# A change to a kernel

A Trainium2 kernel in Tile. Each change is traced through the code before it is run; then its result is given, and at the end why.

## The reference

~~~python
import jax, jax.numpy as jnp
from jax import lax
import numpy as np
D_MODEL = 1024
BATCH = 1
SEQ = 1024
DEPTH = 2
N_MIXERS = 2
N_MLA = (DEPTH + 1) // 2
N_SGU = DEPTH // 2
BRANCH_W = 2 * D_MODEL
MLA_HEADS = 16
NOPE_DIM = 128
ROPE_DIM = 64
V_DIM = BRANCH_W // MLA_HEADS
Q_LORA = 384
KV_LORA = 256
ROPE_THETA = 10000.0
Q_BLOCK = 128
ATTN_SCALE = (NOPE_DIM + ROPE_DIM) ** -0.5
MLA_IN_W = Q_LORA + KV_LORA + ROPE_DIM + BRANCH_W
CHUNK = 128
SGU_GROUPS = 16
SGU_GW = BRANCH_W // SGU_GROUPS
SGU_IN_W = 3 * BRANCH_W
EPS = 1e-6
LN_EPS = 1e-5
kernel_name = "hybrid_mla_chunked_sgu_trunk"
def rms_norm(x, g):
    xf = x.astype(jnp.float32)
    y = xf * lax.rsqrt(jnp.mean(xf * xf, axis=-1, keepdims=True) + EPS)
    return (y * g.astype(jnp.float32)).astype(x.dtype)
def layer_norm(x, g, b):
    xf = x.astype(jnp.float32)
    mu = jnp.mean(xf, axis=-1, keepdims=True)
    var = jnp.mean(jnp.square(xf - mu), axis=-1, keepdims=True)
    y = (xf - mu) * lax.rsqrt(var + LN_EPS)
    return (y * g.astype(jnp.float32) + b.astype(jnp.float32)).astype(x.dtype)
def rope_tables(positions, dtype):
    inv_freq = 1.0 / (ROPE_THETA ** (jnp.arange(0, ROPE_DIM, 2, dtype=jnp.float32) / ROPE_DIM))
    ang = positions.astype(jnp.float32)[..., None] * inv_freq
    return jnp.cos(ang).astype(dtype), jnp.sin(ang).astype(dtype)
def apply_rope(x, cos, sin):
    x1, x2 = jnp.split(x, 2, axis=-1)
    return jnp.concatenate([x1 * cos - x2 * sin, x2 * cos + x1 * sin], axis=-1)
def mla_branch(xn, w_in, q_norm_g, kv_norm_g, w_uq, w_ukv, cos, sin):
    B, S, _ = xn.shape
    h = xn @ w_in
    c_q, c_kv, k_r, gate = jnp.split(h, [Q_LORA, Q_LORA + KV_LORA, Q_LORA + KV_LORA + ROPE_DIM], axis=-1)
    c_q = rms_norm(c_q, q_norm_g)
    c_kv = rms_norm(c_kv, kv_norm_g)
    q = (c_q @ w_uq).reshape(B, S, MLA_HEADS, NOPE_DIM + ROPE_DIM)
    q_nope = q[..., :NOPE_DIM]
    q_rope = apply_rope(q[..., NOPE_DIM:], cos[:, :, None, :], sin[:, :, None, :])
    kv = (c_kv @ w_ukv).reshape(B, S, MLA_HEADS, NOPE_DIM + V_DIM)
    k_nope = kv[..., :NOPE_DIM]
    v = kv[..., NOPE_DIM:]
    k_rope = apply_rope(k_r, cos, sin)
    nb = S // Q_BLOCK
    qn_b = q_nope.reshape(B, nb, Q_BLOCK, MLA_HEADS, NOPE_DIM).transpose(1, 0, 2, 3, 4)
    qr_b = q_rope.reshape(B, nb, Q_BLOCK, MLA_HEADS, ROPE_DIM).transpose(1, 0, 2, 3, 4)
    k_pos = jnp.arange(S)
    neg = jnp.finfo(jnp.float32).min
    def attend(args):
        qn, qr, bi = args
        s = (jnp.einsum('bqhd,bkhd->bhqk', qn, k_nope, preferred_element_type=jnp.float32)
             + jnp.einsum('bqhr,bkr->bhqk', qr, k_rope, preferred_element_type=jnp.float32)) * ATTN_SCALE
        q_pos = bi * Q_BLOCK + jnp.arange(Q_BLOCK)
        causal = k_pos[None, :] <= q_pos[:, None]
        p = jax.nn.softmax(jnp.where(causal, s, neg), axis=-1).astype(v.dtype)
        return jnp.einsum('bhqk,bkhd->bqhd', p, v)
    o = lax.map(attend, (qn_b, qr_b, jnp.arange(nb)))
    o = o.transpose(1, 0, 2, 3, 4).reshape(B, S, MLA_HEADS * V_DIM)
    return o * jax.nn.silu(gate)
def sgu_branch(xn, w_in, ln_g, ln_b, w_s, b_s):
    B, S, _ = xn.shape
    u, v, gate = jnp.split(xn @ w_in, 3, axis=-1)
    u = jax.nn.gelu(u, approximate=False)
    v = layer_norm(jax.nn.gelu(v, approximate=False), ln_g, ln_b)
    vb = v.reshape(B, S // CHUNK, CHUNK, SGU_GROUPS, SGU_GW)
    tri = jnp.tril(jnp.ones((CHUNK, CHUNK), dtype=bool))
    w = jnp.where(tri[None], w_s, 0).astype(v.dtype)
    sv = jnp.einsum('gts,bcsgd->bctgd', w, vb) + b_s.T[None, None, :, :, None].astype(v.dtype)
    return u * sv.reshape(B, S, BRANCH_W) * jax.nn.silu(gate)
def setup_inputs(seed: int = 0) -> dict:
    key = jax.random.key(seed)
    ks = jax.random.split(key, 20)
    f32 = jnp.float32
    nrm = lambda k, shape, fan_in: jax.random.normal(k, shape, f32) * (fan_in ** -0.5)
    gain = lambda k, shape: 1.0 + 0.01 * jax.random.normal(k, shape, f32)
    x = jax.random.normal(ks[0], (BATCH, SEQ, D_MODEL), f32)
    positions = jnp.broadcast_to(jnp.arange(SEQ, dtype=jnp.int32)[None, :], (BATCH, SEQ))
    return {
        "x": x,
        "positions": positions,
        "norm_g": gain(ks[1], (DEPTH, D_MODEL)),
        "final_g": gain(ks[2], (D_MODEL,)),
        "mla_w_in": nrm(ks[3], (N_MLA, D_MODEL, MLA_IN_W), D_MODEL),
        "mla_q_norm_g": gain(ks[4], (N_MLA, Q_LORA)),
        "mla_kv_norm_g": gain(ks[5], (N_MLA, KV_LORA)),
        "mla_w_uq": nrm(ks[6], (N_MLA, Q_LORA, MLA_HEADS * (NOPE_DIM + ROPE_DIM)), Q_LORA),
        "mla_w_ukv": nrm(ks[7], (N_MLA, KV_LORA, MLA_HEADS * (NOPE_DIM + V_DIM)), KV_LORA),
        "mla_w_o": nrm(ks[8], (N_MLA, BRANCH_W, D_MODEL), BRANCH_W),
        "sgu_w_in": nrm(ks[9], (N_SGU, D_MODEL, SGU_IN_W), D_MODEL),
        "sgu_ln_g": gain(ks[10], (N_SGU, BRANCH_W)),
        "sgu_ln_b": 0.01 * jax.random.normal(ks[11], (N_SGU, BRANCH_W), f32),
        "sgu_w_s": nrm(ks[12], (N_SGU, SGU_GROUPS, CHUNK, CHUNK), CHUNK),
        "sgu_b_s": gain(ks[13], (N_SGU, SGU_GROUPS, CHUNK)),
        "sgu_w_o": nrm(ks[14], (N_SGU, BRANCH_W, D_MODEL), BRANCH_W),
    }
def reference(x, positions, norm_g, final_g, mla_w_in, mla_q_norm_g, mla_kv_norm_g,
              mla_w_uq, mla_w_ukv, mla_w_o, sgu_w_in, sgu_ln_g, sgu_ln_b, sgu_w_s,
              sgu_b_s, sgu_w_o):
    cos, sin = rope_tables(positions, x.dtype)
    for i in range(DEPTH):
        xn = rms_norm(x, norm_g[i])
        j = i // N_MIXERS
        if i % N_MIXERS == 0:
            y = mla_branch(xn, mla_w_in[j], mla_q_norm_g[j], mla_kv_norm_g[j],
                           mla_w_uq[j], mla_w_ukv[j], cos, sin) @ mla_w_o[j]
        else:
            y = sgu_branch(xn, sgu_w_in[j], sgu_ln_g[j], sgu_ln_b[j],
                           sgu_w_s[j], sgu_b_s[j]) @ sgu_w_o[j]
        x = x + y
    return rms_norm(x, final_g)
_first_inputs = setup_inputs
def setup_inputs(seed=0):
    import zlib
    import numpy as np
    out = dict(_first_inputs(seed))
    spreads = {}
    factors = {'norm_g': 7.552,
     'final_g': 5.565,
     'mla_q_norm_g': 8.0,
     'mla_kv_norm_g': 8.0,
     'sgu_ln_g': 8.0,
     'sgu_ln_b': 8.0,
     'sgu_b_s': 8.0}
    for name, (base, spread) in spreads.items():
        noise = np.random.default_rng([zlib.crc32(name.encode()), seed]).standard_normal(out[name].shape)
        drawn = base * np.exp(spread * noise) if base else spread * noise
        out[name] = __import__('jax').numpy.asarray(drawn.astype(out[name].dtype))
    for name, factor in factors.items():
        out[name] = (out[name] * factor).astype(out[name].dtype)
    return out
_narrow_inputs = setup_inputs
def setup_inputs(seed=0):
    out = dict(_narrow_inputs(seed))
    wider = {'final_g': 6.26, 'sgu_ln_g': 11.66, 'sgu_ln_b': 11.72, 'sgu_b_s': 7.76}
    for name, times in wider.items():
        mean = out[name].mean()
        out[name] = (mean + times * (out[name] - mean)).astype(out[name].dtype)
    return out
_drawn_inputs = setup_inputs
def setup_inputs(seed=0):
    import zlib
    import numpy as np
    out = dict(_drawn_inputs(seed))
    spreads = {}
    factors = {}
    for name, (base, spread) in spreads.items():
        noise = np.random.default_rng([zlib.crc32(name.encode()), seed]).standard_normal(out[name].shape)
        drawn = base * np.exp(spread * noise) if base else spread * noise
        out[name] = __import__('jax').numpy.asarray(drawn.astype(out[name].dtype))
    for name, factor in factors.items():
        out[name] = (out[name] * factor).astype(out[name].dtype)
    return out
~~~

## The kernel

This version passes the check below. Parts that the changes do not touch are left out, as marked.

~~~python
from contextlib import ExitStack, contextmanager
import numpy as np
import concourse.bacc as bacc
import concourse.bass as bass
import concourse.tile as tile
from concourse import mybir
from concourse.bass_utils import run_bass_kernel_spmd
from concourse.masks import make_identity
F32 = mybir.dt.float32
F32R = mybir.dt.float32r
I32 = mybir.dt.int32
AF = mybir.ActivationFunctionType
ALU = mybir.AluOpType
AX = mybir.AxisListType
PSUM = bass.MemoryType.PSUM
DRAM = bass.MemoryType.DRAM
P = 128
S = 1024
D = 1024
KT = D // P
NT = S // P
HALF = 512
# ... lines 23 to 54 left out
class Builder:
    def __init__(self, ctx, tc, a):
# ... lines 57 to 59 left out
        self.wp = ctx.enter_context(tc.tile_pool(name="wp", reuse_waits="tile", bufs=4))
        self.dr = ctx.enter_context(tc.tile_pool(name="dr", bufs=1, space=DRAM))
        self.xp = ctx.enter_context(tc.tile_pool(name="xp", reuse_waits="tile", bufs=1))
# ... lines 63 to 76 left out
    def nm(self, s):
        self.n += 1
        return f"{s}_{self.n}"
# ... lines 80 to 85 left out
        h, l = (self.wp.tile([P, 1024], F32R, tag=z, name=self.nm(z)) for z in ("wh", "wl"))
# ... lines 87 to 125 left out
    def token_sums(self, out, *tots):
        for t in range(out.shape[-1]):
            for i, tot in enumerate(tots):
                mm = self.nc.tensor.matmul(
                    out[:, t:t + 1], tot[:, t * P:(t + 1) * P], self.ones[:, :1],
                    start=i == 0, stop=i == len(tots) - 1,
                )
                if t == i == 0:
                    self.tc.keep_in_program_order(mm)
    def share(self, outs, r):
        d = self.dr.tile([r.shape[-1], P], F32, name=self.nm("share"))
        self.nc.sync.dma_start(d.rearrange("t p -> p t"), r)
        row = d.rearrange("(o t) p -> o (t p)", o=1)
        for i, out in enumerate(outs):
            w = out.shape[-1]
            self.nc.sync.dma_start(out, row[:, i * w:(i + 1) * w].partition_broadcast(P))
# ... lines 142 to 157 left out
    def rope_tables(self, pool, dr):
        nc, a = self.nc, self.a
        W = S // 4
# ... lines 161 to 166 left out
        def t(dt=F32):
            n[0] += 1
            return pool.tile([P, W], dt, name=f"rt{n[0]}", tag="rt", bufs=4)
# ... lines 170 to 173 left out
        ah = pool.tile([P, W], F32R, name="ah")
        v.tensor_copy(ah, ang)
        ah = ah.bitcast(F32)
        al = pool.tile([P, W], F32, name="al")
        v.tensor_tensor(al, ang, ah, op=ALU.subtract)
        acc = pool.tile([P, W], F32, name="turn")
        v.tensor_scalar(acc, ah, IW45, None, op0=ALU.mult)
        v.scalar_tensor_tensor(acc, al, IW34, acc, op0=ALU.mult, op1=ALU.add)
        for src, w in ((ah, IW3), (al, IW2), (al, IW1), (ah, IW2), (ah, IW1)):
# ... lines 183 to 186 left out
            v.tensor_tensor(acc, acc, p, op=ALU.add)
        outs = []
        for shift, scale in ((0.25, TWO_PI_LO), (0.0, TWO_PI_LO), (0.0, -TWO_PI_LO)):
            u, m, o = t(), t(), t()
            v.tensor_scalar(u, acc, shift, None, op0=ALU.add)
            v.tensor_scalar(m, u, MAGIC, None, op0=ALU.add)
# ... lines 193 to 195 left out
            d = dr.tile([4, 32, W], F32, name=self.nm("tabd"))
# ... lines 197 to 206 left out
    def rope(self, out, pss, tab, pool, scale=None):
        nc = self.nc
        raw = pool.tile([P, S], F32, tag="raw", name=self.nm("raw"), bufs=1)
        sw = pool.tile([P, S], F32, tag="sw", name=self.nm("sw"), bufs=1)
        for h, ps in enumerate(pss):
            c = slice(h * HALF, (h + 1) * HALF)
            if scale is None:
                nc.scalar.activation(raw[:, c], ps, AF.Copy)
            else:
                nc.vector.tensor_tensor(raw[:, c], ps, scale[:, c], op=ALU.mult)
                ps = raw[:, c]
            nc.vector.tensor_tensor(out[:, c], ps, tab[0][:, c], op=ALU.mult)
        for b in range(4):
            nc.sync.dma_start(sw[32 * b:32 * b + 32], raw[32 * (b ^ 1):32 * (b ^ 1) + 32])
        nc.gpsimd.tensor_tensor(sw, sw, tab[1], op=ALU.mult)
        nc.gpsimd.tensor_tensor(out, out, sw, op=ALU.add)
    def proj_t(self, wh, wl, xh, xl, nk, h, ps, col=0):
        b = ps.tile([P, HALF], F32, tag="g", name=self.nm("pj"))
        c = slice(h * HALF, (h + 1) * HALF)
        for k in range(nk):
            w = slice(col, col + P)
            self.mm3(b, wh[:, k, w], wl[:, k, w], xh[:, k, c], xl[:, k, c], k == 0, k == nk - 1)
        return b
    def latents(self, xnh, xnl, cq, ckv, rb, ps, lp):
        nc, a, v = self.nc, self.a, self.nc.vector
        halves = [slice(h * HALF, (h + 1) * HALF) for h in range(2)]
        raw = [lp.tile([P, S], F32, name=f"raw{m}") for m in range(5)]
        tot = {}
        def square(g, h, src):
# ... lines 236 to 238 left out
            else:
                sq = lp.tile([P, HALF], F32, tag="sq", name=self.nm("sq"), bufs=2)
                nc.scalar.activation(sq, src, AF.Square)
                v.tensor_tensor(tot[g, h], tot[g, h], sq, op=ALU.add)
        def take(m, h, b):
            v.tensor_copy(raw[m][:, halves[h]], b)
            square("q" if m < 3 else "kv", h, b)
        def sums(g):
            b = ps.tile([P, HALF], F32, tag="g", name=self.nm("ssq"))[:, :NT]
            for h in range(2):
                self.token_sums(b[:, 4 * h:4 * h + 4], tot[g, h])
            return b
        def col(s):
            return lp.tile([P, NT], F32, tag="col", name=self.nm(s), bufs=4)
        def scale_x():
            r = self.r0 = lp.tile([P, NT], F32, name="r0")
            self.rstd(r, sums("x"), 1.0 / D, EPS)
            self.share([rb], r)
        def finish(g):
            nk, m0, (ch, cl) = {"q": (3, 0, cq), "kv": (2, 3, ckv)}[g]
            t = col("t")
            v.tensor_tensor(t, sums(g), self.r0, op=ALU.mult)
            v.tensor_tensor(t, t, self.r0, op=ALU.mult)
            self.rstd(t, t, 1.0 / (nk * P), EPS)
            nc.gpsimd.tensor_tensor(t, t, self.r0, op=ALU.mult)
            b = [lp.tile([P, HALF], F32, tag="tot", name=self.nm("rq"), bufs=4) for _ in range(2)]
            self.share(b, t)
            def rest():
                for h, c in enumerate(halves):
                    for m in range(nk):
                        x = raw[m0 + m][:, c]
                        v.scalar_tensor_tensor(
                            x, x, self.lg[:, m0 + m:m0 + m + 1], b[h], op0=ALU.mult, op1=ALU.mult
                        )
                        self.split(ch[:, m, c], cl[:, m, c], x, nc.gpsimd)
            return rest
        acc = {(m, h): ps.tile([P, HALF], F32, tag="g", name=self.nm("pq")) for m in range(3) for h in range(2)}
        for k in range(KT):
            if k == 0:
                nc.sync.dma_start(self.x[0][:, :HALF], a["x"][0][:, :HALF])
            if k % 2 == 0:
                wh, wl = self.weights(a["w_cq"][k // 2], [P, 768], v if k == 0 else None, step=384)
# ... lines 281 to 288 left out
            for c in halves if k < 2 else [slice(0, S)]:
                x, hi, lo = self.x[k][:, c], xnh[:, k, c], xnl[:, k, c]
                nc.scalar.activation(hi, x, AF.Copy, scale=g)
                v.scalar_tensor_tensor(lo, x, g, hi.bitcast(F32), op0=ALU.mult, op1=ALU.subtract)
            for h, c in enumerate(halves):
                for m in range(3):
                    w = slice((k % 2) * 384 + m * P, (k % 2) * 384 + (m + 1) * P)
                    self.mm3(acc[m, h], wh[:, w], wl[:, w], xnh[:, k, c], xnl[:, k, c], k == 0, k == KT - 1)
            for j in (k - 2,) if k < KT - 1 else range(k - 2, KT):
# ... lines 298 to 303 left out
        load = lambda i: self.weights(a["w_lat"][i], [P, KT, P])
        proj = lambda w, h: self.proj_t(*w, xnh, xnl, KT, h, ps)
        w3, w4 = load(0), load(1)
        take(3, 0, proj(w3, 0))
        scale_x()
        fin = finish("q")
        take(3, 1, proj(w3, 1))
        take(4, 0, proj(w4, 0))
        w5 = load(2)
# ... lines 313 to 315 left out
        fin = finish("kv")
# ... lines 317 to 319 left out
    def mla(self):
# ... lines 321 to 324 left out
        with ExitStack() as st:
# ... lines 326 to 332 left out
            with ExitStack() as s2:
                ps = s2.enter_context(tc.tile_pool(name="ps_a", reuse_waits="tile", bufs=8, space=PSUM))
                xnp = s2.enter_context(tc.tile_pool(name="xn", reuse_waits="tile", bufs=1))
                xnh = xnp.tile([P, KT, S], F32R, name="xnh")
                xnl = xnp.tile([P, KT, S], F32R, name="xnl")
                rb = xnp.tile([P, S], F32, name="rb")
                with tc.tile_pool(name="lat", reuse_waits="tile", bufs=1) as lp:
                    kr_ps = self.latents(xnh, xnl, cq, ckv, rb, ps, lp)
                with tc.tile_pool(name="gt", reuse_waits="tile", bufs=2) as gp:
                    tab = [gp.tile([P, S], F32, name=f"tab{i}", bufs=1) for i in range(2)]
                    with tc.tile_pool(name="rt", reuse_waits="tile", bufs=1) as rp:
                        self.load_tables(tab, self.rope_tables(rp, self.dr))
# ... lines 345 to 348 left out
                    def query_rope(p):
                        wh, wl = self.weights(a["w_qr"][p], [P, 3, P])
                        pss = [self.proj_t(wh, wl, *cq, 3, h, ps) for h in range(2)]
# ... lines 352 to 354 left out
                    for m in range(NH):
                        wh, wl = self.weights(a["w_gate"][m], [P, KT, P])
                        g = gp.tile([P, S], F32, tag="gate", name=self.nm("gate"))
                        for h in range(2):
                            b = self.proj_t(wh, wl, xnh, xnl, KT, h, ps)
# ... lines 360 to 365 left out
                        elif 3 <= m < 3 + NPAIR:
                            query_rope(m - 3)
            self.rest = self.attention(st, cq, ckv, ka, kb)
    def proj_items(self, w, xs, nk, h, ps, evac):
        st = {}
        c = slice(h * HALF, (h + 1) * HALF)
        def go(k):
            if k == 0:
                st["b"] = ps.tile([P, HALF], F32, tag="g", name=self.nm("pj"))
            wh, wl = w()
            self.mm3(st["b"], wh[:, k], wl[:, k], xs[0][:, k, c], xs[1][:, k, c], k == 0, k == nk - 1)
# ... lines 377 to 380 left out
    def merge(a, b):
        ta, tb = sum(c for c, _ in a) or 1, sum(c for c, _ in b) or 1
# ... lines 383 to 391 left out
    def attention(self, st, cq, ckv, ka, kb):
        tc, nc, a = self.tc, self.nc, self.a
        ap = st.enter_context(tc.tile_pool(name="att", reuse_waits="tile", bufs=2))
        op = self.tail.enter_context(tc.tile_pool(name="op", reuse_waits="tile", bufs=4, side="right"))
        ps = self.tail.enter_context(
            tc.tile_pool(name="ps_g", reuse_waits="tile", bufs=2, space=PSUM, side="right")
        )
        self.ps_tail = ps
# ... lines 400 to 402 left out
        K, Q, QS, V, O, WQ, WV, WO, GATE, PR = ({} for _ in range(10))
        half = lambda h: slice(h * HALF, (h + 1) * HALF)
# ... lines 405 to 407 left out
        def load_head(n):
            wh, wl = self.weights(a["w_qk"][n], [P, 5, P])
            WQ[n] = wh[:, :3], wl[:, :3]
            WQ[n, "k"] = wh[:, 3:], wl[:, 3:]
        def load_val(p):
            WV[p] = self.weights(a["w_kv"][p], [P, 2, 256])
        def load_out(p):
            WO[p] = [self.weights(a["w_o"][2 * p + j], [P, D]) for j in range(2)]
        def key(n, h):
# ... lines 417 to 425 left out
            return self.proj_items(lambda: WQ[n, "k"], ckv, 2, h, ps, evac)
        def query_rope(p, h):
            r = tile_("gate", F32, 3)
            nc.sync.dma_start(r, self.qrope[p][:, half(h)])
            qs = QS[p, h] = tile_("qs", bufs=2, shape=(P, 2, HALF))
            for i in range(2):
                own, other = slice(64 * i, 64 * i + 64), slice(64 - 64 * i, 128 - 64 * i)
                nc.scalar.activation(qs[own, i], r[own], AF.Copy)
                nc.vector.tensor_tensor(qs[other, i], r[own], qs[own, i].bitcast(F32), op=ALU.subtract)
        def query(n, h):
# ... lines 436 to 438 left out
            out = self.proj_items(lambda: WQ[n], cq, 3, h, ps, evac)
            return ([(0, lambda: query_rope(n // 2, h))] if n and n % 2 == 0 else []) + out
        def val(p, t2):
            st = {}
            def go(i, k):
                if (i, k) == (0, 0):
                    st["b"] = ps.tile([P, HALF], F32, tag="g", name=self.nm("pv"))
# ... lines 446 to 454 left out
        def out_proj(p, h):
            st = {}
            def go(m, j):
                if j == 0:
                    st[m] = ps.tile([P, HALF], F32, tag="g", name=self.nm("po"))
                oh, ol = O[p, j, h]
                wh, wl = WO[p][j]
                c = slice(m * P, (m + 1) * P)
                self.mm3(st[m], wh[:, c], wl[:, c], oh, ol, j == 0, j == 1)
                if j == 1:
                    x = self.x[m][:, half(h)]
                    nc.vector.tensor_tensor(x, x, st[m], op=ALU.add)
                    if p == NPAIR - 1 and h == 0:
                        square(m)
# ... lines 469 to 474 stand in the diff
            if m == 0:
# ... lines 476 to 484 stand in the diff
            st = {}
            p, j, h = n // 2, n % 2, i // 4
            q = slice((i % 4) * P, (i % 4 + 1) * P)
            ends = [0, min(L, HALF)] if nb == 1 else [0, HALF - P if i == 4 else HALF, L]
            off = HALF - ends[1] if nb == 2 else 0
            def go(c, part):
# ... lines 491 to 494 left out
                if part == 0:
                    qh, ql = Q[n, h]
                    k0 = c * (HALF - P)
                    kh, kl = (z[:, kr.start - k0:kr.stop - k0] for z in K[n, c])
                    self.mm3(o, qh[:, q], ql[:, q], kh, kl, True, False)
# ... lines 500 to 505 left out
            def softmax():
                b = st["b"][:, off:off + L]
                dg = b[:, L - P:]
                nc.vector.tensor_tensor(dg, dg, self.cmask, op=ALU.add)
# ... lines 510 to 521 left out
        def apply(n):
            p, j = n // 2, n % 2
            acc, steps = {}, []
# ... lines 525 to 537 left out
            def product(h, part, t):
                if h not in acc:
                    acc[h] = ps_v.tile([P, HALF], F32, tag="v", name=self.nm("pv"))
                if (h, part[0][0]) in ((0, 1), (1, 0)) and (n, h) not in GATE:
                    GATE[n, h] = tile_("gate", F32, 3)
                    nc.sync.dma_start(GATE[n, h], self.gates[n][:, half(h)])
                w = 0
                for k, i0, i1 in part:
                    o = acc[h][:, i0 * P:i1 * P]
                    c = slice(w, w + (i1 - i0) * P)
                    w = c.stop
                    d = slice((k % 2) * 256 + j * P, (k % 2) * 256 + (j + 1) * P)
                    vh, vl = (z[:, d] for z in V[p, k // 2])
                    self.mm3(o, vh, vl, t["h"][:, c], t["l"][:, c], k == 0, k == 4 * h + i1 - 1)
                if k == 4 * h + 3:
                    g_ = GATE[n, h]
                    nc.vector.tensor_tensor(g_, acc[h], g_, op=ALU.mult)
                    O[p, j, h] = [op.tile([P, HALF], F32R, tag=z, name=self.nm(z)) for z in ("oh", "ol")]
                    self.split(*O[p, j, h], g_, nc.vector if n == NH - 1 else nc.gpsimd)
            for h, part in parts:
                t = {}
                n_t = sum(i1 - i0 for _, i0, i1 in part)
                steps.append((
                    (n_t * 109, lambda h=h, part=part, t=t: transpose(h, part, t)),
                    (n_t * 160, lambda h=h, part=part, t=t: product(h, part, t)),
                ))
            return steps
# ... lines 565 to 575 left out
        emit(self.merge(sum((score(0, i) for i in range(4)), []), val(0, 2) + val(0, 3) + key(1, 0) + query(1, 0)))
        pending = []
        for n in range(NH):
            p, j = n // 2, n % 2
            nxt = n + 1 if n + 1 < NH else None
            sc = sum((score(n, i) for i in range(4, NT)), [])
# ... lines 582 to 586 left out
            if j == 0:
                fill += val(p, 2) + val(p, 3) if p else []
                wo = out_proj(p - 1, 1) if p else []
            else:
                wo = [(0, lambda: load_out(p))] + out_proj(p, 0)
            if nxt is not None:
# ... lines 593 to 595 left out
                fill += wo[:cut] + key(nxt, 1) + query(nxt, 1) + wo[cut:]
            else:
                fill += wo
            steps = apply(n)
# ... lines 600 to 602 left out
            scale = sum(c for c, _ in fill) / sum(target)
# ... lines 604 to 607 left out
            for s in range(10):
                main = [steps[s][0]] + pending + slots[s]
                pending = [steps[s][1]]
# ... lines 611 to 618 left out
    BANKS = {1: "b", 2: "b", 5: "y", 6: "x", 7: "x", 4: "x", 3: "y"}
    OPENS = (1, 5, 6)
    CLOSES = (2, 3, 4)
    def sgu(self):
        tc, nc, a = self.tc, self.nc, self.a
        v, half = nc.vector, lambda h: slice(h * HALF, (h + 1) * HALF)
        self.vsp = [self.dr.tile([P, NT, 256], F32, name=f"v{i}") for i in range(8)]
        self.usp = [self.dr.tile([P, S], F32, name=f"u{i}") for i in range(16)]
        self.xsp = [self.dr.tile([P, S], F32, name=f"xs{i}") for i in range(KT)]
        with ExitStack() as st:
# ... lines 629 to 632 left out
            with ExitStack() as s2:
                xo = s2.enter_context(tc.tile_pool(name="xo", reuse_waits="tile", bufs=1))
                rp = s2.enter_context(tc.tile_pool(name="raw", reuse_waits="tile", bufs=6))
                ps = s2.enter_context(tc.tile_pool(name="ps_b", reuse_waits="tile", bufs=2, space=PSUM))
# ... lines 637 to 640 left out
                RAW = {}
                def load(g, names):
                    src, q = groups[g][1:3]
                    for n in names:
                        t = RAW[g, n] = rp.tile([P, 1024], F32, tag="raw", name=self.nm("raw"))
                        nc.sync.dma_start(t, src[q, ("a0", "b0", "b1", "a1").index(n)])
                def prep(g, i):
                    R = lambda n: RAW[g, n]
# ... lines 649 to 655 stand in the diff
                        v.tensor_tensor(z, z, R("a0"), op=ALU.subtract)
                    elif i == 7:
                        z = R("b0")
                        v.tensor_tensor(z, R("a0"), z, op=ALU.subtract)
                    elif i == 2:
                        z = R("a1")
                    elif i == 4:
                        z = R("b1")
                    else:
                        z = R("s")
                        v.tensor_tensor(z, R("a1"), z, op=ALU.subtract)
                    wh, wl = (self.wp.tile([P, 1024], F32R, tag=t, name=self.nm(t)) for t in ("wh", "wl"))
                    self.split(wh, wl, z, nc.gpsimd if i in (1, 2, 4) else v)
                    return wh, wl
                def product(g, i, w, B):
# ... lines 671 to 681 stand in the diff
                            for k in range(4):
                                if kind == "v":
                                    tok = slice((2 * s + e) * P, (2 * s + e + 1) * P)
                                    o = b[:, e * 256:(e + 1) * 256]
                                    w_ = slice(k * 256, (k + 1) * 256)
                                    ops = [(xh[:, k, tok], wh[:, w_]), (xh[:, k, tok], wl[:, w_]), (xl[:, k, tok], wh[:, w_])]
                                else:
                                    o = b
                                    w_ = slice((4 * s + k) * P, (4 * s + k + 1) * P)
                                    ops = [(wh[:, w_], xh[:, k]), (wh[:, w_], xl[:, k]), (wl[:, w_], xh[:, k])]
                                for l_, m_ in ops:
                                    last = k == 3 and l_ is ops[2][0] and e == (kind == "v")
                                    nc.tensor.matmul(
                                        o, l_, m_, start=opens and n == 0, stop=closes and last, skip_group_check=True
# ... lines 696 to 704 stand in the diff
                    src = c if src is None else src
                    if kind == "v":
                        nc.scalar.activation(c, src, AF.Gelu)
                        for e in range(2):
                            v.bn_stats(stats[:, 4 * t + 2 * s + e, 2 * q + f], c[:, e * 256:(e + 1) * 256])
                        nc.scalar.dma_start(
                            self.vsp[2 * q + f][:, 4 * t + 2 * s:4 * t + 2 * s + 2],
                            c.rearrange("p (e d) -> p e d", e=2),
                        )
                    elif kind == "u":
                        nc.scalar.activation(c, src, AF.Gelu)
                    else:
                        nc.scalar.activation(c, src, AF.Silu)
                        nc.gpsimd.tensor_tensor(c, c, place(g - 1, s, f, t), op=ALU.mult)
                        nc.scalar.dma_start(self.usp[4 * q + 2 * s + f][:, half(t)], c)
# ... lines 720 to 733 stand in the diff
                        elif i == 7:
                            v.tensor_tensor(c22, x, c21, op=ALU.add)
                            v.tensor_tensor(c22, y, c22, op=ALU.add)
                            finish(g, s, 1, 1)
                        elif i == 2:
                            finish(g, s, 0, 0, b)
                        elif i == 4:
                            v.tensor_tensor(c21, x, c21, op=ALU.add)
                            finish(g, s, 1, 0)
                        elif i == 3:
                            v.tensor_tensor(c12, y, c12, op=ALU.add)
                            finish(g, s, 0, 1)
                groups = [("u", a["w_u"], 0, 2), ("g", a["w_sg"], 0, 0), ("u", a["w_u"], 1, 1), ("g", a["w_sg"], 1, 2)]
# ... lines 747 to 759 stand in the diff
                    t = tmp[:, (0, 1, 2, 3)[k if k < 2 else 2 + k % 2]]
                    nc.scalar.activation(t, x, AF.Square)
                    if k > 1:
                        v.tensor_tensor(tot[h, k % 2], tot[h, k % 2], t, op=ALU.add)
                    else:
                        tot[h, k] = t
                    nc.sync.dma_start(self.xsp[k][:, half(h)], x)
                def share(h, b):
                    self.rstd(r[:, 4 * h:4 * h + 4], b, 1.0 / D, EPS)
                    rb[h] = stp.tile([P, HALF], F32, tag="rb", name=self.nm("rb"), bufs=1)
                    self.share([rb[h]], r[:, 4 * h:4 * h + 4])
                def normed(h, k):
                    x = self.x[k][:, half(h)]
                    v.scalar_tensor_tensor(
                        x, x, self.ng[:, KT + k:KT + k + 1], rb[h], op0=ALU.mult, op1=ALU.mult
# ... lines 775 to 777 left out
                q_ = lambda kh, t, k: self.x[4 * kh + k][:, half(t)]
# ... lines 779 to 781 left out
                load(0, ("a0", "a1"))
                load(1, ("a0", "a1"))
                load(0, ("b0", "b1"))
                self.residual = lambda k: square(1, k)
                def quarter(i, kh, k):
                    normed(0, 4 * kh + k)
                    cut(i, k, q_(kh, 0, k))
# ... lines 789 to 796 stand in the diff
                B = {}
                def sums(i):
                    for k in range(4):
                        b11, b21, b12, b22 = (q_(kh, t, k) for t in range(2) for kh in range(2))
                        if i == 5:
                            normed(1, k)
                            v.tensor_tensor(b11, b12, b11, op=ALU.subtract)
                            cut(5, k, b11)
                        elif i == 6:
                            normed(1, 4 + k)
                            v.tensor_tensor(b11, b22, b11, op=ALU.subtract)
                            cut(6, k, b11)
                        elif i == 7:
                            v.tensor_tensor(b12, b22, b12, op=ALU.subtract)
                            cut(7, k, b12)
                        elif i == 4:
                            v.tensor_tensor(b21, b21, b11, op=ALU.subtract)
                            cut(4, k, b21)
                        else:
                            cut(3, k, b22)
                for q, (g, i) in enumerate(steps):
                    if g == 0 and i in (5, 6, 7, 4, 3):
# ... lines 819 to 829 stand in the diff
                        self.token_sums(b, tot[1, 0])
                        share(1, b)
                        self.tail.close()
# ... lines 833 to 841 stand in the diff
                            v.bn_aggr(mv[:, t], stats[:, t])
                        self.rstd(rs, mv[:, :, 1], 1.0, LN_EPS)
                        v.scalar_tensor_tensor(nmr, mv[:, :, 0], -1.0, rs, op0=ALU.mult, op1=ALU.mult)
                    if (g, i) == (len(groups) - 2, 3):
                        for k in range(4):
                            nc.sync.dma_start(self.x[k], self.xsp[k])
            self.sgu_groups(st, rs, nmr)
    def sgu_groups(self, st, rs, nmr):
        tc, nc, a = self.tc, self.nc, self.a
        gp = st.enter_context(tc.tile_pool(name="gp", reuse_waits="tile", bufs=1))
        ps = st.enter_context(tc.tile_pool(name="ps_c", reuse_waits="tile", bufs=8, space=PSUM))
        self.wf = st.enter_context(tc.tile_pool(name="wfb", reuse_waits="tile", bufs=3))
        U, H, VN = {}, {}, {}
        half = lambda h: slice(h * HALF, (h + 1) * HALF)
        v_first = gp.tile([P, NT, 256], F32, tag="v", name=self.nm("v"), bufs=2)
        self.ones_r = gp.tile([P, P], F32R, name="ones_r")
        nc.vector.tensor_copy(self.ones_r, self.ones)
        ln = gp.tile([P, 2, 16], F32, name="lngb")
        nc.sync.dma_start(ln, a["ln"])
# ... lines 861 to 866 stand in the diff
            ws = gp.tile([P, 2, P], F32, tag="ws", name=self.nm("ws"), bufs=1)
            nc.sync.dma_start(ws, a["ws"][:, 2 * p:2 * p + 2])
            for j in range(2):
                u = U[p, j] = gp.tile([P, S], F32, tag="u", name=self.nm("u"), bufs=4)
                nc.sync.dma_start(u, self.usp[2 * p + j])
            wsp = gp.tile([P, 2, 2, P], F32R, tag="wsp", name=self.nm("wsp"), bufs=2)
            nc.gpsimd.affine_select(
                out=ws, in_=ws, pattern=[[0, 2], [1, P]], compare_op=ALU.is_ge, fill=0.0, base=0,
                channel_multiplier=-1,
            )
            self.split(wsp[:, :, 0], wsp[:, :, 1], ws)
            for t in range(NT):
                nc.scalar.activation(v[:, t], v[:, t], AF.Identity, bias=nmr[:, t:t + 1], scale=rs[:, t:t + 1])
                if t % 4 == 3:
# ... lines 881 to 886 stand in the diff
                b = ps.tile([P, 2, 2, P], F32, tag="g", name=self.nm("wsum"))
                nc.tensor.matmul(b, self.ones_r, wsp, start=True, stop=True)
                for j in range(2):
                    s = ln[:, 1, 2 * p + j:2 * p + j + 1]
                    for z in (1, 0):
                        nc.vector.scalar_tensor_tensor(bs[:, j], b[:, j, z], s, bs[:, j], op0=ALU.mult, op1=ALU.add)
            T = {}
            def unit(h, j, e):
# ... lines 895 to 902 left out
                b = ps.tile([P, 2, 2, P], F32, tag="g", name=self.nm("sv"))
# ... lines 904 to 908 left out
                nc.vector.scalar_tensor_tensor(
                    th, b[:, :, 1], gain, bs[:, j].unsqueeze(1).broadcast_to([P, 2, P]), op0=ALU.mult, op1=ALU.add
                )
                nc.vector.scalar_tensor_tensor(th, b[:, :, 0], gain, th, op0=ALU.mult, op1=ALU.add)
                if e == 1:
                    t = t.rearrange("p c t -> p (c t)")
                    nc.gpsimd.tensor_tensor(t, t, U[p, j][:, half(h)], op=ALU.mult)
                    self.split(hh[:, half(h)], hl[:, half(h)], t, nc.gpsimd)
            return [(1, shift)] + [(2, lambda z=z: unit(*z)) for z in np.ndindex(2, 2, 2)]
        def load_out(p):
            return [self.weights(a["w_so"][2 * p + j], [P, D]) for j in range(2)]
        ready = []
        def add_out(p, wo, c, m):
            b = ps.tile([P, HALF], F32, tag="g", name=self.nm("po"))[:, :c.stop - c.start]
            f = slice(m * P, (m + 1) * P)
            for j in range(2):
                hh, hl = H[p, j]
                wh, wl = wo[j]
                self.mm3(b, wh[:, f], wl[:, f], hh[:, c], hl[:, c], j == 0, j == 1)
            x = self.x[m][:, c]
            nc.vector.tensor_tensor(x, x, b, op=ALU.add)
            return x
        def out_items(p, wo, c0, n):
            return [(1, lambda m=m: add_out(p, wo, slice(c0, c0 + n), m)) for m in range(KT)]
        def out_proj(p, wo, c0, n):
# ... lines 934 to 937 left out
            for m in range(KT):
                x = add_out(p, wo, c, m)
                if p == 7:
# ... lines 941 to 944 left out
                    if n == HALF and 1 < m < KT - 1:
                        (nc.vector, nc.gpsimd)[m % 2].tensor_tensor(tot[m % 2], tot[m % 2], t, op=ALU.add)
                    elif n < HALF and 0 < m < KT - 1:
                        nc.vector.tensor_tensor(tot[0], tot[0], t, op=ALU.add)
                if ready and m:
                    ready.pop(0)()
            if p == 7:
                ready.extend(final(c, (tot if n == HALF else tot[:1]) + [t]))
        def final(c, tots):
# ... lines 954 to 956 left out
            def combine():
                for z in tots[1:]:
                    nc.vector.tensor_tensor(tots[0], tots[0], z, op=ALU.add)
            def rms():
                b = ps.tile([P, HALF], F32, tag="g", name=self.nm("ssq"))[:, :n // P]
                self.token_sums(b, *(tots[:1] if c.stop < S else tots))
                self.rstd(r, b, 1.0 / D, EPS)
                if c.stop < S:
                    z = st["z"] = st["b"] = gp.tile([P, HALF], F32, tag="rb", name=self.nm("rb"))[:, :n]
                    self.share([z], r)
                if n == HALF:
                    st["y"] = self.xt[:, :, c]
                else:
                    st["y"] = gp.tile([P, KT, n], F32, tag=("vh", "vl")[c.stop == S], name=self.nm("y"), bufs=2)
                for m in range(KT):
                    nc.scalar.activation(st["y"][:, m], self.x[m][:, c], AF.Copy, scale=self.fg[:, m:m + 1])
            def scale():
                b = st["b"] = ps.tile([P, HALF], F32, tag="g", name=self.nm("rb"))[:, :n]
# ... lines 975 to 977 left out
                nc.scalar.activation(z, b, AF.Copy)
# ... lines 979 to 984 left out
            cuts = [(m, m + 1, m % 3 > 0) for m in range(KT)] if n == HALF else [(5, 6, 1), (0, 2, 0), (6, 8, 1), (2, 5, 0)]
            parts = [lambda z=z: part(*z) for z in cuts]
            if c.stop < S:
                return [combine] + wait * 3 + [rms] + wait * 4 + parts
            ready[:0] = [rms, scale]
            return parts
# ... lines 991 to 1001 stand in the diff
                norm(p + 2)
                run(self.merge(out_items(p, wo, 0, HALF) + out_items(p, wo, HALF, HALF), mix(p + 1)))
                wo = load_out(p + 1)
            else:
                run(self.merge(out_items(p, wo, 0, HALF), mix(p + 1)))
        last = load_out(7)
        out_proj(7, last, 0, HALF)
        for c0 in (HALF, HALF + 256):
            out_proj(6, wo, c0, 256)
# ... lines 1011 to 1013 left out
    def build(self):
        nc, a = self.nc, self.a
        self.xt = self.xp.tile([P, KT, S], F32, name="xt")
        self.x = [self.xt[:, k] for k in range(KT)]
# ... lines 1018 to 1020 left out
_SHAPES = {
    "x": ([KT, P, S], F32),
    "pos": ([4, S // 4], I32),
    "freq": ([P, 1], F32),
    "ng": ([P, 2 * KT], F32),
    "lg": ([P, 5], F32),
    "fg": ([P, KT], F32),
    "w_cq": ([4, P, 768], F32),
    "w_lat": ([3, P, KT, P], F32),
    "w_gate": ([NH, P, KT, P], F32),
# ... lines 1031 to 1042 left out
def _layout(x, positions, norm_g, final_g, mla_w_in, mla_q_norm_g, mla_kv_norm_g, mla_w_uq,
# ... lines 1044 to 1057 left out
    return {
        "x": c(x[0].T.reshape(KT, P, S)),
        "pos": c(positions.reshape(4, S // 4)),
        "freq": c(np.tile(INV_FREQ, 4).reshape(P, 1)),
        "ng": c(norm_g.reshape(2, KT, P).transpose(2, 0, 1).reshape(P, 2 * KT)),
        "lg": c(np.concatenate([mla_q_norm_g[0], mla_kv_norm_g[0]]).reshape(5, P).T),
        "fg": c(final_g.reshape(KT, P).T),
# ... lines 1065 to 1079 left out
def build_program():
# ... lines 1081 to 1084 left out
    a["out"] = nc.dram_tensor("out_0_dram", [KT, P, S], F32, kind="ExternalOutput").ap()
# ... lines 1086 to 1094 left out
~~~

## The check

Each version is built for the chip and then run in the instruction-level simulator with its race detector on. The run must end, and the outputs must be finite and agree with the reference within bounds. A version can fail by a data race, a semaphore race, a deadlock, NaN or inf, wrong values, a read of memory that it has not written, or a refusal by the build. The simulator fills memory that was never written with NaN and refuses most reads of bytes that still belong to an earlier tile. Tile gives a tile its slot at its first write; tiles of one tag take their slots in the order in which the code first writes them, while other ready work may be reordered; a deadlock over slots is found when the kernel is built.

## Change 1, to the kernel above

~~~diff
--- before.py
+++ after.py
@@ -469,6 +469,11 @@
                     elif p == NPAIR - 1:
                         self.residual(m)
             return [(650, lambda m=m, j=j: go(m, j)) for m in range(KT) for j in range(2)]
+        def first_sums():
+            b = ps.tile([P, HALF], F32, tag="g", name=self.nm("ssq"))[:, :4]
+            self.token_sums(b, self.first_tot)
+            return b
+        self.first_sums = first_sums
         def square(m):
             t = self.wf.tile([P, HALF], F32, tag="wf", name=self.nm("sq"), bufs=3)
             nc.scalar.activation(t, self.x[m][:, half(0)], AF.Square)
@@ -476,9 +481,6 @@
                 self.first_tot = t
             else:
                 nc.gpsimd.tensor_tensor(self.first_tot, self.first_tot, t, op=ALU.add)
-            if m == KT - 1:
-                self.first_sums = ps.tile([P, HALF], F32, tag="g", name=self.nm("ssq"))[:, :4]
-                self.token_sums(self.first_sums, self.first_tot)
         def score(n, i):
             L = (i + 1) * P
             nb = 1 if L <= HALF else 2
@@ -649,7 +651,8 @@
                     if i == 1:
                         z = R("a0")
                     elif i == 5:
-                        z = RAW[g, "s"] = rp.tile([P, 1024], F32, tag="raw", name=self.nm("sum"))
+                        z = R("b1") if g < 2 else rp.tile([P, 1024], F32, tag="raw", name=self.nm("sum"))
+                        RAW[g, "s"] = z
                         v.tensor_tensor(z, R("b0"), R("b1"), op=ALU.add)
                     elif i == 6:
                         z = R("s")
@@ -671,11 +674,12 @@
                     kind = groups[g][0]
                     wh, wl = w
                     xh, xl = X[i][:, 0], X[i][:, 1]
-                    opens, closes = i in self.OPENS or (g, i) == (1, 2), i in self.CLOSES or (g, i) == (1, 1)
+                    opens, closes = i in self.OPENS, i in self.CLOSES
+                    z = self.BANKS[i]
                     for s in range(2):
-                        z = "e" if (g, i) == (1, 1) else self.BANKS[i]
                         if opens:
-                            B[g, z, s] = (pse if z == "e" else ps).tile([P, HALF], F32, tag=z, name=self.nm(f"p{z}"))
+                            t = {"b": "e", "x": "b", "y": "e"}[z] if g == 1 else z
+                            B[g, z, s] = (pse if t == "e" else ps).tile([P, HALF], F32, tag=t, name=self.nm(f"p{z}"))
                         b = B[g, z, s]
                         n = 0
                         for e in range(2 if kind == "v" else 1):
@@ -696,9 +700,9 @@
                                     )
                                     n += 1
                 def place(g, s, f, t):
-                    z = places[groups[g][3]]
-                    f_ = 2 * s + f
-                    return z[:, f_, half(t)]
+                    if g == 1:
+                        return places[3 + f][:, half(s)] if t == 0 else self.xt[:, 2 * (1 - f) + s, half(1)]
+                    return places[groups[g][3]][:, 2 * s + f, half(t)]
                 def finish(g, s, f, t, src=None):
                     kind, _, q, _ = groups[g]
                     c = place(g, s, f, t)
@@ -720,14 +724,8 @@
                 def evacuate(g, i, B):
                     for s in range(2):
                         c11, c12, c21, c22 = (place(g, s, f, t) for f in range(2) for t in range(2))
-                        b, x, y, e = (B.get((g, z, s)) for z in "bxye")
-                        if g == 1 and i in (1, 2):
-                            continue
-                        if g == 1 and i == 5:
-                            nc.scalar.activation(c21, e, AF.Copy)
-                            v.tensor_tensor(c11, b, c21, op=ALU.add)
-                            finish(g, s, 0, 0)
-                        elif i == 1:
+                        b, x, y = (B.get((g, z, s)) for z in "bxy")
+                        if i == 1:
                             nc.scalar.activation(c21, b, AF.Copy)
                         elif i == 6:
                             v.tensor_tensor(c12, x, c21, op=ALU.add)
@@ -747,13 +745,14 @@
                 groups += [("v", a["w_v"], q, q % 2) for q in range(4)]
                 groups += [("u", a["w_u"], 2, 2), ("g", a["w_sg"], 2, 0), ("u", a["w_u"], 3, 1), ("g", a["w_sg"], 3, 2)]
                 usual = (1, 5, 6, 7, 2, 4, 3)
-                steps = [(0, 1), (0, 2), (1, 1), (1, 2)] + [(g, i) for g in range(2) for i in (5, 6, 7, 4, 3)]
+                steps = [(0, 1), (0, 2), (1, 1), (1, 2)] + [(g, i) for i in (5, 6, 7, 4, 3) for g in range(2)]
                 steps += [(g, i) for g in range(2, len(groups)) for i in usual]
                 W = {}
-                AHEAD = 3
                 def ahead(q):
-                    if q < len(steps):
-                        W[q] = prep(*steps[q])
+                    for k in range(len(W), min(q + 1, len(steps))):
+                        W[k] = prep(*steps[k])
+                early = {1: [(1, ("b0", "b1"))], 6: [(0, ("b1",))], 7: [(1, ("b1",))], 8: [(0, ("a1",))],
+                         9: [(1, ("a1",))], 10: [(2, ("a0",))], 11: [(2, ("b0", "b1"))], 13: [(2, ("a1",))]}
                 rb, tot = {}, {}
                 def square(h, k):
                     x = self.x[k][:, half(h)]
@@ -789,8 +788,8 @@
                 ahead(0)
                 for k in range(KT):
                     nc.sync.dma_start(self.xsp[k][:, :HALF], self.x[k][:, :HALF])
-                share(0, self.first_sums)
-                side = [(1, lambda i=i, kh=kh, k=k: quarter(i, kh, k)) for i, kh in ((1, 0), (2, 1)) for k in range(4)]
+                side = [(8, lambda: share(0, self.first_sums()))]
+                side += [(1, lambda i=i, kh=kh, k=k: quarter(i, kh, k)) for i, kh in ((1, 0), (2, 1)) for k in range(4)]
                 for _, f in self.merge(self.rest, side):
                     f()
                 ahead(1)
@@ -819,11 +818,12 @@
                         if i == 3:
                             X[3] = operand(3)
                         sums(i)
-                    early = {0: {5: ("b0", "b1"), 7: ("a1",)}, 1: {5: ("a0", "b0"), 6: ("b1",), 4: ("a1",)}}
-                    names = early.get(g, {5: ("a0", "b0"), 7: ("b1",), 3: ("a1",)}).get(i)
-                    if names and g + 1 < len(groups):
+                    for z in early.get(q, ()):
+                        load(*z)
+                    names = {5: ("a0", "b0"), 7: ("b1",), 3: ("a1",)}.get(i)
+                    if g > 1 and names and g + 1 < len(groups):
                         load(g + 1, names)
-                    product(g, i, W.pop(q), B)
+                    product(g, i, W[q], B)
                     if q == 0:
                         b = self.ps_tail.tile([P, HALF], F32, tag="g", name=self.nm("ssq"))[:, :4]
                         v.tensor_tensor(tot[1, 0], tot[1, 0], tot[1, 1], op=ALU.add)
@@ -833,9 +833,9 @@
                         cx = s2.enter_context(tc.tile_pool(name="cx", reuse_waits="tile", bufs=1))
                         pse = s2.enter_context(tc.tile_pool(name="pse", reuse_waits="tile", bufs=2, space=PSUM))
                         places = (self.xt[:, :4], self.xt[:, 4:], cx.tile([P, 4, S], F32, name="cx"))
-                        ahead(2)
+                        places += tuple(self.wp.tile([P, 1024], F32, tag=t, name=self.nm("c")) for t in ("wh", "wl"))
                     evacuate(g, i, B)
-                    ahead(q + AHEAD)
+                    ahead(q + 2 + (q > 11))
                     if i == 3 and groups[g][:1] + groups[g][2:3] == ("v", 3):
                         mv = stp.tile([P, NT, 2], F32, name="mv")
                         for t in range(NT):
@@ -861,6 +861,7 @@
         def norm(p):
             v = v_first if p == 0 else gp.tile([P, NT, 256], F32, tag="v", name=self.nm("v"), bufs=2)
             nc.sync.dma_start(v, self.vsp[p])
+            ins = nc.cur_bb.bb.instructions[-1]
             vh, vl = (gp.tile([P, NT, 256], F32R, tag=z, name=self.nm(z), bufs=2) for z in ("vh", "vl"))
             bs = gp.tile([P, 2, P], F32, tag="bs", name=self.nm("bs"), bufs=2)
             nc.sync.dma_start(bs, a["bs"][p:p + 1].partition_broadcast(P))
@@ -881,6 +882,7 @@
                     c = slice(t - 3, t + 1)
                     self.split(vh[:, c], vl[:, c], v[:, c])
             VN[p] = vh, vl, wsp, bs
+            return ins
         def mix(p):
             vh, vl, wsp, bs = VN[p]
             def shift():
@@ -991,11 +993,11 @@
         def run(items):
             for _, f in items:
                 f()
-        norm(0)
-        wo = load_out(0)
-        for k in range(4, KT):
-            nc.sync.dma_start(self.x[k], self.xsp[k])
-        norm(1)
+        with tc.issue_after(norm(0)):
+            wo = load_out(0)
+            for k in range(4, KT):
+                nc.sync.dma_start(self.x[k], self.xsp[k])
+            norm(1)
         run(mix(0))
         for p in range(7):
             if p < 6:
~~~

### Trace

1. The diff in order:
- `first_sums` becomes a function that allocates a "g" bank when called.
- `square` loses its last-trip sum.
- `prep` i=5 writes the sum over `R("b1")` for g<2.
- `product` drops the special (1,1)/(1,2) openings and maps group 1's banks b→e, x→b, y→e.
- `place` for g=1 uses two `wp` tiles ("wh", "wl") when t=0 and `self.xt[:, 2 * (1 - f) + s, half(1)]` when t=1.
- `evacuate` loses the g=1 exceptions.
- `steps` alternates groups 0 and 1 after the first four entries; `ahead` fills up to q; `early` schedules raw reloads.
- `share(0, ...)` moves into `side`, and `W.pop` becomes `W[q]`.
- `norm` returns its first DMA instruction, and `issue_after` wraps the following loads.

2. The steps by number: 0 (0,1), 1 (0,2), 2 (1,1), 3 (1,2), 4 (0,5), 5 (1,5), 6 (0,6), 7 (1,6), 8 (0,7), 9 (1,7), 10 (0,4), 11 (1,4), 12 (0,3), 13 (1,3).

3. Sum of squares. Does `self.first_tot` exist when `share(0, self.first_sums())` runs? The old code consumed the finished sum before the merge, and only the call has moved into the merge. The share entry stands in `side` ahead of every `quarter`, so `rb[0]` is written before `normed(0, ...)`. An open `st[m]` bank plus the ssq bank makes two, equal to `bufs=2`. The contents of `self.rest` are left out, but one open accumulator at a time fits.

4. Raw slots, 6 of them. At the start: g0 a0, a1, b0, b1 and g1 a0, a1. At q=1, b0 and b1 of group 1 need two slots: g0 a1 is free after prep of step 1, and g1 a1 after prep of step 3. That prep comes later in the code, but needs no new raw tile and nothing from those DMAs, so no cycle forms. At q=6 the b1 of group 0 waits for prep of step 8, which last reads g0 a0 and b0; again independent. At q=8 and q=9 the a1 reloads take slots of g1 a0/b0. The reloads precede their reads: b1 loaded at q=6 is read by prep of step 10 at q=8; a1 loaded at q=8 is read by prep of step 12 at q=10. The in-place sum is elementwise at identical addresses, and b1 is fetched again before i=4.

5. Weight slots, 4 per tag. With one slot held by a place, W[q], W[q+1] and W[q+2] take three. At q=12 `ahead(15)` adds W[14] and W[15]; live then are the place, 13, 14 and 15, since W[12] ended with its product. Four fit.

6. PSUM. `ps` has three tags of 2 and `pse` has 2, eight banks. (1,1) opens e at q=2, and its last read is at q=3. (1,5) opens y in e at q=5. (1,6) opens x in b at q=7, while group 0's b was last read at q=1. Group 0 keeps x and y. Each tile fills a whole bank, so `start` of one clears the bits of no other, which is the zero-region rule of the Trainium skill's PSUM page. No open sum is lost.

7. Places for t=0. `c21` of group 1 is `places[4][:, half(s)]`, first written at q=2; `c11` is `places[3][:, half(s)]`, first written at q=3. Both tiles exist from q=0. The gate product reads `place(0, ...)`, finished one step earlier in each pair. These are sound.

8. Places for t=1. For f=0 the row is 2+s: `c12` of group 1 is xt rows 2 and 3, columns 512 to 1023. For f=1 the row is s: `c22` is rows 0 and 1 of the same columns. What still lives there? `self.x[k]` is `self.xt[:, k]`, and `q_(0, 1, k)` is `self.x[k][:, half(1)]`, named `b12` in `sums`, for k=0..3. So the places overlay b12 exactly.

9. When is b12 last read? `sums(5)` at q=4 reads it; `sums(7)` at q=8 computes `v.tensor_tensor(b12, b22, b12, op=ALU.subtract)` and then `cut(7, k, b12)`. The guard `g == 0 and i in (5, 6, 7, 4, 3)` puts `sums(7)` at q=8 and nowhere sooner.

10. When is the place first written? `evacuate(1, 6, B)` at q=7 runs `v.tensor_tensor(c12, x, c21, op=ALU.add)` for s=0 and s=1. These write rows 2 and 3, half(1). That is before q=8. In the old order group 1's i=6 followed all of group 0's sums, so this hazard is new. Could another copy feed operand 7? Its printed source is only b12 through `cut(7, k, b12)`, and the `xsp` copies return to `self.x` only near the end of the groups.

11. Run by hand: q=7, s=0 gives xt[:,2,512:] = x bank + c21, s=1 likewise for row 3. At q=8, k=0 and 1 are right; k=2 and 3 give b22 minus a partial gate product instead of b22 minus the normalised activations. `X[7]` is therefore wrong for half of the contraction rows of each quarter. It feeds (0,7) and (1,7), hence c22 of u and gate, half(1), for the first quarter of w_u and w_sg. Tile's tracking orders the overlapping accesses in program order, so this is no race; all bytes are written and finite.

12. The other t=1 place: `c22` in rows 0 and 1 is first written at q=9, after `sums(7)`. `sums(4)` reads b21 and b11, and `sums(3)` reads b22, none of them in rows 0 to 3 of half(1). Those are clear. The later xt writers, group 2 with place 1 (rows 4 to 7), follow q=12.

13. `norm` takes `instructions[-1]` right after its `dma_start`; `issue_after` adds only same-engine ordering to later loads, and `norm(0)` precedes them. `mix(0)` is outside the block. The Trainium skill does not say anything on this builder list.

14. Weighing: slots, banks and reload order close. The overwrite of b12 rows 2 and 3 at q=7 ahead of `sums(7)` at q=8 is certain on every schedule. The damage should reach usp for tokens 512 to 1023 with relative error of order one in those channels, then the output. The forecast is finite but wrong values.

Verdict before the run: it gives wrong values (chance of passing: 5 in 100).

### Result

The version gave wrong values.

~~~text
output 0 (1, 1024, 1024): relative error 1.121e+00 (under 2e-2 is asked for); farthest at (0, 620, 882): 19.20408821105957 for -16.608564376831055
~~~

## Trying a fix

Steps 8 to 10 found it. Output 0's 1.121e+00, farthest at (0, 620, 882), fits the damaged `X[7]`, which every group's `product` reads. With group 1's `c12` kept in these xt rows, a repair has to run `sums(7)` before `evacuate(1, 6, B)`; no xt row is free then, and exchanging steps 7 and 8 needs no more space.

~~~diff
--- before.py
+++ after.py
@@ -746,5 +746,6 @@
                 groups += [("u", a["w_u"], 2, 2), ("g", a["w_sg"], 2, 0), ("u", a["w_u"], 3, 1), ("g", a["w_sg"], 3, 2)]
                 usual = (1, 5, 6, 7, 2, 4, 3)
-                steps = [(0, 1), (0, 2), (1, 1), (1, 2)] + [(g, i) for i in (5, 6, 7, 4, 3) for g in range(2)]
+                steps = [(0, 1), (0, 2), (1, 1), (1, 2), (0, 5), (1, 5), (0, 6), (0, 7), (1, 6), (1, 7)]
+                steps += [(g, i) for i in (4, 3) for g in range(2)]
                 steps += [(g, i) for g in range(2, len(groups)) for i in usual]
                 W = {}
~~~

`sums(7)` now reads b12 at q=7, the place is first written at q=8, and c22 follows at q=9. Raw tiles stay within six: prep of (0, 7) only frees g0 a0 and b0 sooner, and `b1` still arrives before prep of i=4. Weights stay at four per tag. Group 0's x bank takes 6 and 7 back to back, as later groups do. Left-out operand code and a second hidden value fault are the remaining risks. Chance of passing: 89 in 100.

The patched version passed the check.

The pass confirms that `b12` is used up before group 1's i=6 lands in it, and that slots and banks close; it was not run on a chip. The patch cures the fault. It gives up alternation at i=6 and 7: (0,7) follows (0,6) directly in the same x banks, with no group 1 product between. Calling `sums(7)` once, ahead of (1,6)'s evacuation, would also put the last read of `b12` before the first new write; the slots of the `X` operands are in left-out lines. The `issue_after` hunk had no test alone.

## Why change 1 failed

Tile keeps overlapping accesses to one tile in program order, so here, where all the bytes are written, a wrong order in the code becomes wrong values and not a race. The loss also runs the other way: the in-place write of `sums(7)` replaced group 1's partial `c12`, to which i=3 later adds `y`. Before the change all of group 0's `sums` ended before (1,5), and (1,1) and (1,2) skipped evacuation. A chip would compute the same wrong values.

The trace in hindsight. The forecast was right; steps 8 to 10 found the cause.

Step 5: "live then are the place, 13, 14 and 15" is false. The "wh" place is last used at q=3 by (1,2) and the "wl" place at q=11 by (1,4), so three are live.

Step 7: "finished one step earlier in each pair" fails for i=2, which is q=1 against q=3.

Step 11: "hence c22 of u and gate, half(1)" is too narrow. The x bank keeps product 7 until i=4, so `c21`, half(0), is wrong too, and `sums(7)` destroys group 1's `c12`. Its "for the first quarter of w_u and w_sg" is too narrow as well: `product` reads `X[i]` for every group and no printed line cuts `X[7]` again after q=8, so (g,7) of every later group, those of `w_v` included, uses the wrong operand. Step 14's "for tokens 512 to 1023" falls likewise.

Step 3 rested partly on left-out `self.rest`. The patched version's pass settles the slot, bank and reload doubts in the simulator for its own order, which differs from the traced one at steps 7 and 8.

To carry over. When a change interleaves two groups and keeps one group's results in a buffer whose old contents the other still reads, list for each row the last read and the first new write by step number, and check in-place updates in both directions.
